# A change to a kernel

A Trainium2 kernel in Tile. Each change is traced through the code before it is run; then its result is given, and at the end why.

## The inputs

From the reference program:

~~~python
D_MODEL = 1024
BATCH = 1
SEQ = 1024
DEPTH = 1
GRID_W = 64
N_META = 16
EPS = 1e-6
NA_HEADS = 8
NA_HEAD_DIM = 64
NA_WIDTH = NA_HEADS * NA_HEAD_DIM
NA_WIN_H = 8
NA_WIN_W = 16
HG_HEADS = 4
HG_DK = 128
HG_DV = 128
HG_KDIM = HG_HEADS * HG_DK
HG_VDIM = HG_HEADS * HG_DV
HG_CHUNK = 16
D_FF = 4 * D_MODEL
IN_SPLIT = (NA_WIDTH, NA_WIDTH, NA_WIDTH,
            HG_KDIM, HG_KDIM, HG_KDIM, HG_VDIM, HG_VDIM,
            D_MODEL, D_MODEL)
IN_COLS = sum(IN_SPLIT)
kernel_name = "hybrid_natten_hgrn2_griffin_block"
_drawn_inputs = setup_inputs
def setup_inputs(seed: int = 0) -> dict:
    key = jax.random.key(seed)
    ks = jax.random.split(key, 14)
    f32 = jnp.float32
    nrm = lambda k, shape, s: jax.random.normal(k, shape, f32) * s
    return {
        "x": nrm(ks[0], (BATCH, SEQ, D_MODEL), 1.0),
        "meta_tokens": nrm(ks[1], (N_META, D_MODEL), 1.0),
        "w_in": nrm(ks[2], (DEPTH, D_MODEL, IN_COLS), D_MODEL ** -0.5),
        "w_na_out": nrm(ks[3], (DEPTH, NA_WIDTH, D_MODEL), NA_WIDTH ** -0.5),
        "w_hg_out": nrm(ks[4], (DEPTH, HG_VDIM, D_MODEL), HG_VDIM ** -0.5),
        "w_o": nrm(ks[5], (DEPTH, D_MODEL, D_MODEL), D_MODEL ** -0.5),
        "w_up": nrm(ks[6], (DEPTH, D_MODEL, D_FF), D_MODEL ** -0.5),
        "w_down": nrm(ks[7], (DEPTH, D_FF, D_MODEL), D_FF ** -0.5),
        "norm_mix": 1.0 + nrm(ks[8], (DEPTH, D_MODEL), 0.05),
        "norm_mlp": 1.0 + nrm(ks[9], (DEPTH, D_MODEL), 0.05),
        "norm_final": 1.0 + nrm(ks[10], (D_MODEL,), 0.05),
        "hg_norm": 1.0 + nrm(ks[11], (DEPTH, HG_VDIM), 0.05),
        "na_rpb": nrm(ks[12], (DEPTH, NA_HEADS, 2 * NA_WIN_H - 1, 2 * NA_WIN_W - 1), 0.1),
        "hg_lb_logits": nrm(ks[13], (2, DEPTH + 1, HG_KDIM), 0.5),
    }
def setup_inputs(seed=0):
    import zlib
    import numpy as np
    out = dict(_drawn_inputs(seed))
    spreads = {}
    factors = {'hg_norm': 3.246, 'na_rpb': 8.0, 'hg_lb_logits': 3.418}
    for name, (base, spread) in spreads.items():
        noise = np.random.default_rng([zlib.crc32(name.encode()), seed]).standard_normal(out[name].shape)
        drawn = base * np.exp(spread * noise) if base else spread * noise
        out[name] = __import__('jax').numpy.asarray(drawn.astype(out[name].dtype))
    for name, factor in factors.items():
        out[name] = (out[name] * factor).astype(out[name].dtype)
    return out
~~~

## The kernel

This version passes the check below. Parts that the changes do not touch are left out, as marked.

~~~python
from contextlib import ExitStack
import numpy as np
import concourse.bass as bass
import concourse.tile as tile
from concourse import mybir
from concourse.masks import make_identity
from concourse._compat import with_exitstack
F32 = mybir.dt.float32
F32R = mybir.dt.float32r
I32 = mybir.dt.int32
AF = mybir.ActivationFunctionType
ALU = mybir.AluOpType
AX = mybir.AxisListType
AP = bass.AP
PSUM = bass.MemoryType.PSUM
P = 128
D = 1024
KC = D // P
T = 1024
TH = 512
NM = 16
ROWS = 16
NSTRIP = 8
NPAIR = 4
NHG = 4
DFF = 4096
EPS = 1e-6
BIG = 1e30
C_QN, C_KN, C_VN, C_Q, C_ZF, C_ZB, C_I, C_G, C_GN, C_GH = (
    0, 512, 1024, 1536, 2048, 2560, 3072, 3584, 4096, 5120)
NLEV = 7
SW = P + NM
def fap(t, off, dims):
    while len(t.shape) > 2:
        t = t.rearrange("p a b -> p (a b)") if len(t.shape) == 3 else t.rearrange("p a b c -> p (a b c)")
    a = t[:, 0:1]
    return AP(a.tensor, a.offset + off, [list(a.ap[0])] + [list(d) for d in dims])
@with_exitstack
def layer(ctx: ExitStack, tc: tile.TileContext, x, meta, w_in, w_na, w_hg, w_o, w_up, w_dn,
          g_mix, g_mlp, g_fin, gain, bias, lbl, lmask, wmask, out):
    nc = tc.nc
    pe, act, dve, pool, sp = nc.tensor, nc.scalar, nc.vector, nc.gpsimd, nc.sync
    cp = ctx.enter_context(tc.tile_pool(name="cp", bufs=1))
    up_s, wps = ExitStack(), ExitStack()
    up = up_s.enter_context(tc.tile_pool(name="up", bufs=1))
    padp = ctx.enter_context(tc.tile_pool(name="padp", bufs=1, side="right"))
    padp.tile([P, 56], F32, name="pad")
    wp = wps.enter_context(tc.tile_pool(name="wp", bufs=2))
    banks = {"mm": ctx.enter_context(tc.tile_pool(name="ps_mm", bufs=2, space=PSUM))}
    ps_stack = ExitStack()
    mm_cycle = []
    def psum_pools(**bufs):
        ps_stack.close()
        mm_cycle[:] = ["mm"] * 2 + ["mx"] * bufs.get("mx", 0)
        for tag, n in bufs.items():
            banks[tag] = ps_stack.enter_context(
                tc.tile_pool(name=f"ps_{tag}", bufs=n, space=PSUM, reuse_waits="tile"))
    def bank(tag, name):
        return banks[tag].tile([P, 4, P], F32, tag=tag, name=name)
    ctx.callback(ps_stack.close)
    psum_pools(mx=1, a=3, b=2)
    ident = cp.tile([P, P], F32, name="ident")
    make_identity(nc, ident)
    half_c = cp.tile([P, 8], F32, name="half")
    pool.memset(half_c, -0.5)
    gain_sb = cp.tile([P, NHG], F32, name="gain_sb")
    lb_sb = cp.tile([P, 2, NHG], F32, name="lb_sb")
    oml_sb = cp.tile([P, 2, NHG], F32, name="oml_sb")
    def mm_tile(n=512, name="mm"):
        mm_cycle.append(mm_cycle.pop(0))
        return bank(mm_cycle[-1], name).rearrange("p a b -> p (a b)")[:, :n]
    def rsqrt_mean(dst, ssq, n, tmp):
        pool.tensor_scalar(tmp, ssq, 1.0 / n, EPS, op0=ALU.mult, op1=ALU.add)
        pool.tensor_tensor(dst, tmp, half_c[:tmp.shape[0], :tmp.shape[1]], op=ALU.pow)
    def split(hi, lo, src):
        act.copy(hi, src)
        dve.tensor_tensor(lo, src, hi.bitcast(F32), op=ALU.subtract)
    def norm_transpose(sp_pool, src, g_bc, dst, c0, n, nbuf):
        ssq = sp_pool.tile([P, 1], F32, tag="ssq", name="ssq", bufs=4)
        rs = sp_pool.tile([P, 1], F32, tag="rs", name="rs", bufs=4)
        tm = sp_pool.tile([P, 1], F32, tag="rtm", name="rtm", bufs=4)
        a = sp_pool.tile([P, D], F32, tag="na", name="na", bufs=nbuf)
# ... lines 83 to 85 left out
        for j in range(2):
            pt = bank("a", "pt")
            for k in range(4):
                pe.transpose(pt[:, k, :n], a[:n, (4 * j + k) * P:(4 * j + k + 1) * P], ident[:n, :n])
            hi = dst[0][:, 4 * j:4 * j + 4, c0:c0 + n]
            lo = dst[1][:, 4 * j:4 * j + 4, c0:c0 + n]
            act.copy(hi, pt[:, :, :n])
            dve.tensor_tensor(lo, pt[:, :, :n], hi.bitcast(F32), op=ALU.subtract)
    def load_block(src, kc, scale=None, eng=dve):
        raw = wp.tile([P, KC, P], F32, tag="raw", name="raw")
        hi = wp.tile([P, KC, P], F32R, tag="hi", name="hi")
        lo = wp.tile([P, KC, P], F32R, tag="lo", name="lo")
        sp.dma_start(raw[:, :kc], src.rearrange("(k p) c -> p k c", p=P))
        if scale is None:
            act.copy(hi[:, :kc], raw[:, :kc])
            eng.tensor_tensor(lo[:, :kc], raw[:, :kc], hi[:, :kc].bitcast(F32), op=ALU.subtract)
        else:
            act.mul(hi[:, :kc], raw[:, :kc], scale)
            dve.scalar_tensor_tensor(
# ... lines 105 to 107 left out
    def mm3(ps, lh, ll, rh, rl, first, last):
        pe.matmul(ps, lh, rh, start=first, stop=False)
        pe.matmul(ps, lh, rl, start=False, stop=False)
        pe.matmul(ps, ll, rh, start=False, stop=last)
    UW = (TH + 64, TH)
    def u_tiles(h, name):
        return [up.tile([P, KC, UW[h]], F32R, tag=f"u{h}{i}", name=f"{name}{h}{i}") for i in range(2)]
    aT = [u_tiles(h, "aT") for h in range(2)]
    with tc.tile_pool(name="p0", bufs=1) as p0:
        g_bc = p0.tile([P, D], F32, name="g_bc")
        xm = p0.tile([NM, D], F32, name="xm")
        xt = [p0.tile([P, D], F32, tag="xt", name="xt", bufs=8) for _ in range(8)]
        def load_x(i):
            sp.dma_start(xt[i], x[i * P:(i + 1) * P, :])
        load_x(0)
        sp.dma_start(xm, meta)
        sp.dma_start(g_bc, g_mix.rearrange("(o d) -> o d", o=1).broadcast_to([P, D]))
        load_x(1)
        load_x(2)
# ... lines 127 to 135 left out
        lt = p0.tile([P, 2, 2, NHG], F32, name="lt")
        sp.dma_start(lt.rearrange("p a b c -> p (a b c)"), lbl)
        mx = p0.tile([P, 2, NHG], F32, name="mx")
# ... lines 139 to 146 left out
    def proj(*args, **kw):
        for _ in proj_steps(*args, **kw):
            pass
    order = []
    for hd in range(NHG):
        if hd == 0:
            order += [C_ZF, C_ZB, C_Q]
        order.append(C_I + hd * P)
        if hd + 1 < NHG:
            order += [C_ZF + (hd + 1) * P, C_ZB + (hd + 1) * P]
        order.append(C_G + hd * P)
        if hd + 1 < NHG:
            order.append(C_Q + (hd + 1) * P)
    for p in range(NPAIR):
        order += [C_QN + p * P, C_KN + p * P, C_VN + p * P]
    def block_of(col):
        return early.pop(col, None) or load_block(w_in[:, col:col + P], KC, -0.125 if C_QN <= col < C_KN else None)
    def proj_steps(col, evac, meta_evac=None):
        hi, lo = block_of(col)
        if col in order[:-1]:
            nxt = order[order.index(col) + 1]
            if nxt not in early:
                early[nxt] = block_of(nxt)
        if meta_evac is not None:
            pieces = [(0, 0, 256, 0, 0), (0, 256, 256 + NM, 256, NM)]
        else:
            pieces = [(0, 0, TH, 0, 0)]
        pieces.append((1, 0, TH, TH, 0))
        for h, c0, n, t0, nm in pieces:
            ps = mm_tile(n)
            for k in range(KC):
                mm3(ps, hi[:, k], lo[:, k], aT[h][0][:, k, c0:c0 + n], aT[h][1][:, k, c0:c0 + n],
                    k == 0, k == KC - 1)
            if nm:
                meta_evac(ps[:, n - nm:])
            evac(ps[:, :n - nm], t0, n - nm)
            yield
    dramp = ctx.enter_context(tc.tile_pool(name="dramp", bufs=1, space=bass.MemoryType.DRAM))
    osp = [[dramp.tile([P, T], F32, name=f"osp{b}_{k}") for k in range(4)] for b in range(2)]
    gsp = [dramp.tile([P, T], F32, name=f"gsp{c}") for c in range(2 * KC)]
    tsp = {v: [dramp.tile([P, TH], F32, name=f"tsp_{v}_{k}") for k in range(4)] for v in ("t1", "t2", "t3", "t4")}
    def block_sums(k, tiles):
        def whole(h, kk):
            r = tiles()
            hi, lo = (t[:, kk, :TH].bitcast(F32) for t in aT[h])
            pool.tensor_tensor(r, hi, lo, op=ALU.add)
            return r
        def minus(v, r, a, b):
            pool.tensor_tensor(r, a, b, op=ALU.subtract)
            pool.dma_start(tsp[v][k], r)
# ... lines 197 to 203 left out
    def gates_of(hd, hp, tiles):
        T0 = hp.tile([P, 2, T], F32, tag="T0", name="T0")
        X0 = hp.tile([P, T], F32, tag="X0", name="X0")
        Y = hp.tile([P, T], F32, tag="Y", name="Y", bufs=2)
        fm = hp.tile([P, NM], F32, tag="fm", name="fm", bufs=2)
        km = hp.tile([P, NM], F32, tag="km", name="km", bufs=2)
        tiles += T0, X0, Y, fm, km
        def gate(d):
            lb = lb_sb[:, d, hd:hd + 1]
            oml = oml_sb[:, d, hd:hd + 1]
            def ev(ps, t0, n):
                sf, sn = (hp.tile([P, TH], F32, tag="gt", name=q, bufs=4) for q in ("sf", "sn"))
                act.activation(sf[:, :n], ps, AF.Sigmoid)
                act.activation(sn[:, :n], ps, AF.Sigmoid, scale=-1.0)
                dve.tensor_scalar(T0[:, 1 - d, t0:t0 + n], sf[:, :n], oml, lb, op0=ALU.mult, op1=ALU.add)
                for par in range(2):
                    dst = X0 if par == d else Y
                    dve.tensor_scalar(fap(dst, t0 + par, [[2, n // 2]]), fap(sn, par, [[2, n // 2]]), oml, None,
                                      op0=ALU.mult)
            def mev(ps):
                act.activation(fm, ps, AF.Sigmoid)
                act.activation(km, ps, AF.Sigmoid, scale=-1.0)
                dve.tensor_scalar(fm, fm, oml, lb, op0=ALU.mult, op1=ALU.add)
                dve.tensor_scalar(km, km, oml, None, op0=ALU.mult)
            return ev, (mev if d == 0 else None)
        zf = proj_steps(C_ZF + hd * P, *gate(0))
        zb = proj_steps(C_ZB + hd * P, *gate(1))
# ... lines 231 to 236 left out
    def hgrn(hd, hp, lmask_get, gates, more):
        T0, X0, Y, fm, km = gates
        def tmp(name):
            return hp.tile([P, TH], F32, tag="tmp", name=name, bufs=4)
        TL = [T0]
        n = T
        for lv in range(NLEV):
            TN = hp.tile([P, 2, n // 2], F32, tag=f"T{lv + 1}", name="TN")
            dve.tensor_tensor(TN.rearrange("p a b -> p (a b)"), fap(TL[-1], 0, [[2, n]]), fap(TL[-1], 1, [[2, n]]),
                               op=ALU.mult)
            TL.append(TN)
            n //= 2
        if last_g:
            proj(*last_g.pop())
        QQ = hp.tile([P, 2, T], F32, tag="QQ", name="QQ")
        qs = [hp.tile([P, TH], F32, tag="q", name="q", bufs=2) for _ in range(2)]
        def ev_q(ps, t0, n):
            h = t0 // TH
            act.activation(qs[h], ps, AF.Sigmoid)
            dve.tensor_tensor(qs[h], qs[h], ps, op=ALU.mult)
            q2 = fap(qs[h], 0, [[0, 2], [1, TH]])
            dve.tensor_tensor(QQ[:, :, t0:t0 + TH], T0[:, :, t0:t0 + TH], q2, op=ALU.mult)
        proj(C_Q + hd * P, ev_q)
        V = hp.tile([P, 8, P], F32, tag="V", name="V")
        Vm = hp.tile([NM, P], F32, tag="Vm", name="Vm")
        def ev_v(ps, t0, n):
            vt = tmp("vt")
            dve.tensor_copy(vt[:, :n], ps)
            pt = bank("b", "vpt")
            for j in range(n // P):
                pe.transpose(pt[:, j], vt[:, j * P:(j + 1) * P], ident)
            dve.tensor_copy(V[:, t0 // P:(t0 + n) // P], pt[:, :n // P])
        def mev_v(ps):
            vt = hp.tile([P, NM], F32, tag="vtm", name="vtm")
            act.copy(vt, ps)
            pt = bank("b", "vmpt")
            pe.transpose(pt[:NM, 0], vt, ident)
            act.copy(Vm, pt[:NM, 0])
        gs = hp.tile([P, T], F32, tag="gs", name="gs")
        def ev_g(ps, t0, n):
            act.activation(gs[:, t0:t0 + n], ps, AF.Sigmoid)
            dve.tensor_tensor(gs[:, t0:t0 + n], gs[:, t0:t0 + n], ps, op=ALU.mult)
        fill = proj_steps(C_I + hd * P, ev_v, mev_v)
        if hd == NHG - 1:
            more = proj_steps(C_G + hd * P, ev_g)
        else:
            last_g.append((C_G + hd * P, ev_g))
        def between(n=1):
            for _ in range(n):
                if next(fill, 0) == 0:
                    next(more, None)
        yield
        A = hp.tile([P, 8, P], F32, tag="A", name="A")
        lmask_sb = lmask_get()
        for hf in range(2):
            tb = hf * TH
            kd = tmp("kd")
            pool.tensor_tensor(kd, X0[:, tb:tb + TH], Y[:, tb:tb + TH], op=ALU.add)
            sc = bank("a", "sc")
            for c in range(4):
                pe.matmul(sc[:, c], kd[:, c * P:(c + 1) * P], qs[hf][:, c * P:(c + 1) * P], start=True, stop=True)
            act.copy(A[:, 4 * hf:4 * hf + 4], sc)
        X, h, n = X0, 1, T
        for lv in range(NLEV):
            scs = []
            TT = TL[lv]
            for hf in range(2):
                tb = hf * TH
                sc = bank("a", "sc")
                for c in range(4):
                    pe.matmul(sc[:, c], X[:, tb + c * P:tb + (c + 1) * P],
                              fap(QQ, tb + c * P, [[2 * h, P // (2 * h)], [T + h, 2], [1, h]]),
                              start=True, stop=True)
                scs.append(sc)
            between()
            Xn = hp.tile([P, T], F32, tag="X", name="X", bufs=3)
            if lv < NLEV - 1:
                g = n // 4
                mid, mid3, ends = [[4 * h, g], [1, 2 * h]], [[4 * h, g], [h, 2], [1, h]], [[4 * h, g], [3 * h, 2], [1, h]]
                dve.tensor_copy(fap(Xn, h, mid), fap(Y, h, mid))
                dve.tensor_tensor(fap(Xn, 0, ends), fap(X, 0, ends),
                                   fap(TT, n + 1, [[4, g], [1 - n, 2], [0, h]]), op=ALU.mult)
                pool.tensor_tensor(fap(Y, h, mid3), fap(X, h, mid3),
                                   fap(TT, 0, [[4, g], [n + 3, 2], [0, h]]), op=ALU.mult)
            else:
                b = n // 2
                hv = [[2 * h, b], [1, h]]
                KB = Xn
                KF = hp.tile([P, T], F32, tag="X", name="KF", bufs=3)
                act.copy(fap(KF, h, hv), fap(Y, h, hv))
                dve.tensor_tensor(fap(KF, 0, hv), fap(X, 0, hv), fap(TT, n + 1, [[2, b], [0, h]]), op=ALU.mult)
                act.copy(fap(KB, 0, hv), fap(Y, 0, hv))
                pool.tensor_tensor(fap(KB, h, hv), fap(X, h, hv), fap(TT, 0, [[2, b], [0, h]]), op=ALU.mult)
            for hf, sc in enumerate(scs):
                tb = hf * TH
                qa = fap(QQ, tb, [[2 * h, n // 4], [T + h, 2], [1, h]])
                dve.tensor_tensor(qa, qa, fap(TT, hf * n // 2 + 1, [[2, n // 4], [n - 1, 2], [0, h]]), op=ALU.mult)
                dve.copy_predicated(A[:, 4 * hf:4 * hf + 4],
                                    lmask_sb[:, lv:lv + 1, :].broadcast_to([P, 4, P]), sc)
            X, h, n = Xn, 2 * h, n // 2
        TC = TL[-1]
        between()
        tl, n, h = fm, NM, 1
        while h < NM:
            pool.tensor_tensor(fap(km, 0, [[2 * h, n // 2], [1, h]]), fap(km, 0, [[2 * h, n // 2], [1, h]]),
                               fap(tl, 1, [[2, n // 2], [0, h]]), op=ALU.mult)
            if n > 2:
                t2 = hp.tile([P, 8], F32, tag="tm", name="tm", bufs=3)
                pool.tensor_tensor(t2[:, :n // 2], fap(tl, 0, [[2, n // 2]]), fap(tl, 1, [[2, n // 2]]), op=ALU.mult)
                tl = t2
            n //= 2
            h *= 2
        kmT = hp.tile([NM, P], F32, tag="kmT", name="kmT")
        pt = bank("b", "kmpt")
        pe.transpose(pt[:NM, 0], km, ident)
        act.copy(kmT, pt[:NM, 0])
        SF = hp.tile([P, 8, P], F32, tag="SF", name="SF")
        SB = hp.tile([P, 8, P], F32, tag="SB", name="SB")
        pu = bank("b", "pum")
        pe.matmul(pu[:, 0], kmT, Vm, start=True, stop=True)
        act.copy(SF[:, 0], pu[:, 0])
        for src, hf, order in ((KF, 0, range(4)), (KB, 1, range(3, -1, -1)), (KF, 1, range(4)),
                               (KB, 0, range(3, -1, -1))):
            pt = bank("a", "kpt")
            for c in order:
                pe.transpose(pt[:, c], src[:, hf * TH + c * P:hf * TH + (c + 1) * P], ident)
            kt = hp.tile([P, 4, P], F32, tag="KT", name="KT", bufs=2)
            dve.tensor_copy(kt, pt)
            pu = bank("b", "pu")
            for c in order:
                g = 4 * hf + c
                if g == (7 if src is KF else 0):
                    continue
                pe.matmul(pu[:, c], kt[:, c], V[:, g], start=True, stop=True)
                if src is KF:
                    dve.scalar_tensor_tensor(SF[:, g + 1], SF[:, g], TC[:, 1, g:g + 1], pu[:, c],
                                             op0=ALU.mult, op1=ALU.add)
                elif g == 7:
                    act.copy(SB[:, 6], pu[:, c])
                else:
                    dve.scalar_tensor_tensor(SB[:, g - 1], SB[:, g], TC[:, 0, g:g + 1], pu[:, c],
                                             op0=ALU.mult, op1=ALU.add)
        pos = {}
        for hf in (1, 0):
            po = pos[hf] = bank("b", "po")
            for c in range(3, -1, -1):
                g = 4 * hf + c
                pe.matmul(po[:, c], A[:, g], V[:, g], start=True, stop=False)
                pe.matmul(po[:, c], QQ[:, 1, g * P:(g + 1) * P], SF[:, g], start=False, stop=(g == 7))
                if g < 7:
                    pe.matmul(po[:, c], QQ[:, 0, g * P:(g + 1) * P], SB[:, g], start=False, stop=True)
        list(more)
        yield
        for hf in (1, 0):
            po = pos[hf]
            sq = tmp("sq").rearrange("p (c v) -> p c v", v=P)
            act.activation(sq, po, AF.Square)
            ss = hp.tile([P, 4], F32, tag="ss", name="ss", bufs=2)
            dve.tensor_reduce(ss, sq, axis=AX.X, op=ALU.add)
            st = hp.tile([P, 4], F32, tag="st", name="st", bufs=2)
            rs = hp.tile([P, 4], F32, tag="hrs", name="hrs", bufs=2)
            rsqrt_mean(rs, ss, P, st)
            on = tmp("on").rearrange("p (c v) -> p c v", v=P)
            dve.tensor_tensor(on, po, fap(rs, 0, [[1, 4], [0, P]]), op=ALU.mult)
            pt = bank("a", "opt")
            for c in range(4):
                pe.transpose(pt[:, c], on[:, c], ident)
            ot = hp.tile([P, TH], F32, tag="ot", name="ot", bufs=2)
            dve.scalar_tensor_tensor(ot, pt.rearrange("p c t -> p (c t)"),
                                     gain_sb[:, hd:hd + 1], gs[:, hf * TH:(hf + 1) * TH],
                                     op0=ALU.mult, op1=ALU.mult)
            sp.dma_start(osp[0][hd][:, hf * TH:(hf + 1) * TH], ot)
    with tc.tile_pool(name="hp", bufs=1, reuse_waits="tile") as hp:
        lm = []
        def lmask_get():
            if not lm:
                lm.append(hp.tile([P, NLEV, P], I32, name="lmask_sb"))
                sp.dma_start(lm[0].rearrange("p l t -> p (l t)"), lmask)
            return lm[0]
        tiles = [[] for _ in range(NHG + 1)]
        ahead = [gates_of(hd, hp, tiles[hd]) for hd in range(NHG)] + [iter(())]
        list(ahead[0])
        prev = None
        for hd in range(NHG):
            cur = hgrn(hd, hp, lmask_get, tiles[hd], ahead[hd + 1])
            next(cur)
            if prev is not None:
                list(prev)
            next(cur)
# ... lines 426 to 428 left out
    gfp = gfs.enter_context(tc.tile_pool(name="gfp", bufs=1, side="right", reuse_waits="tile"))
    psum_pools(mx=1, s=2, t=2, b=1)
    with (tc.tile_pool(name="npr", bufs=1, side="right", reuse_waits="tile") as npr,
          tc.tile_pool(name="np", bufs=1, reuse_waits="tile") as npl):
        QX = [npl.tile([P, 8, P], F32R, name=f"QX{i}") for i in range(2)]
        KS = [npl.tile([P, 8, SW], F32R, name=f"KS{i}") for i in range(2)]
        KL = [npl.tile([P, 8, SW], F32R, name=f"KL{i}") for i in range(2)]
        vT = npl.tile([P, 9, P], F32, name="vT")
        V = npr.tile([P, 9, 2, P], F32R, name="Vn")
        pool.memset(KL[0][64:128].bitcast(F32), 0.0)
        pool.memset(KL[1][0:64].bitcast(F32), 0.0)
        pool.memset(vT[:, 8], 0.0)
        def strips(t, p0, t0, n, w=None):
            a = t[p0:p0 + 64, 0:8, t0 // 8:(t0 + n) // 8]
            return a.rearrange("p s (r c) -> p s r c", c=8)
        def grid(ps, p0):
            return ps[p0:p0 + 64].rearrange("p (r s c) -> p s r c", s=8, c=8)
        for p in range(NPAIR):
            NB = npl.tile([P, 2, 1024], F32, tag="NB", name="NB")
            for i in range(2):
                bs = npl.tile([P, TH], F32, tag="bs", name="bs", bufs=3)[:, :384]
                sp.dma_start(bs, bias[:, (2 * p + i) * 384:(2 * p + i + 1) * 384])
                sp.dma_start(NB[:, i, :1008], wmask)
                for o, j0, m in ((0, 0, 3), (432, 1, 2), (720, 0, 2)):
                    a = NB[:, i, o:o + m * SW].rearrange("p (j c) -> p j c", c=SW)[:, :, :P]
                    pool.tensor_tensor(a, a, bs[:, j0 * P:(j0 + m) * P].rearrange("p (j c) -> p j c", c=P),
                                       op=ALU.subtract)
            def ev_q(ps, t0, n):
                for i in range(2):
                    b = 64 * i
                    hi = strips(QX[i], b, t0, n)
                    act.copy(hi, grid(ps, b))
                    dve.tensor_tensor(strips(QX[i], 64 - b, t0, n), grid(ps, b), hi.bitcast(F32), op=ALU.subtract)
            proj(C_QN + p * P, ev_q)
            def ev_k(ps, t0, n):
                for i in range(2):
                    b = 64 * i
                    hi = strips(KS[i], b, t0, n)
                    act.copy(hi, grid(ps, b))
                    act.copy(strips(KS[i], 64 - b, t0, n), grid(ps, b))
                    dve.tensor_tensor(strips(KL[i], b, t0, n), grid(ps, b), hi.bitcast(F32), op=ALU.subtract)
            def mev_k(ps):
                for i in range(2):
                    b = 64 * i
                    m = ps[b:b + 64].unsqueeze(1).broadcast_to([64, 8, NM])
                    hi = KS[i][b:b + 64, :, P:]
                    act.copy(hi, m)
                    act.copy(KS[i][64 - b:128 - b, :, P:], m)
                    dve.tensor_tensor(KL[i][b:b + 64, :, P:], m, hi.bitcast(F32), op=ALU.subtract)
            proj(C_KN + p * P, ev_k, mev_k)
            def ev_vn(ps, t0, n):
                for i in range(2):
                    act.copy(strips(vT, 64 * i, t0, n), grid(ps, 64 * i))
            def mev_vn(ps):
                act.copy(vT[:, 8, P - NM:], ps)
            proj(C_VN + p * P, ev_vn, mev_vn)
            for b in (0, 4, 8):
                pt = bank("t", "vpt")
                m = min(4, 9 - b)
                for j in range(m):
                    pe.transpose(pt[:, j], vT[:, b + j], ident)
                src = pt[:, :m].rearrange("p j (i d) -> p j i d", i=2)
                act.copy(V[:, b:b + m, :, :64], src)
                dve.tensor_tensor(V[:, b:b + m, :, 64:], src, V[:, b:b + m, :, :64].bitcast(F32), op=ALU.subtract)
            block_sums(p, lambda: npl.tile([P, TH], F32, tag="bs", name="rt", bufs=3))
            po = {}
            OT = npr.tile([P, T], F32, tag="OT", name="OT")
            def scores(s, i):
                js = [j for j in (s - 1, s, s + 1) if 0 <= j < 8]
                w = len(js) * SW
                o = 432 if s == 0 else 720 if s == 7 else 0
                sc = bank("s", "nsc").rearrange("p a b -> p (a b)")
                ksl = KS[i][:, js[0]:js[-1] + 1].rearrange("p s c -> p (s c)")
                kll = KL[i][:, js[0]:js[-1] + 1].rearrange("p s c -> p (s c)")
                pe.matmul(sc[:, :w], QX[i][:, s], ksl, start=True, stop=False)
                pe.matmul(sc[:, :w], QX[i][:, s], kll, start=False, stop=True)
                pr = npr.tile([P, 432], F32, tag="pr", name="pr", bufs=5)
                mn = npr.tile([P, 1], F32, tag="mn", name="mn", bufs=4)
                sm = npr.tile([P, 1], F32, tag="sm", name="sm", bufs=4)
                rc = npr.tile([P, 1], F32, tag="rc", name="rc", bufs=4)
                dve.tensor_tensor_reduce(out=pr[:, :w], in0=sc[:, :w], in1=NB[:, i, o:o + w], scale=1.0,
                                         scalar=3.0e38, op0=ALU.add, op1=ALU.min, accum_out=mn)
                act.activation(pr[:, :w], pr[:, :w], AF.Exp, bias=mn, scale=-1.0, accum_out=sm)
                dve.reciprocal(rc, sm)
                dve.tensor_scalar(pr[:, :w], pr[:, :w], rc, None, op0=ALU.mult)
                return js, pr
            def values(s, i, js, pr):
                g, e = divmod(s, 4)
                if e == 0:
                    po[i] = [npr.tile([P, 22, P], F32R, tag=f"PT{q}", name=f"PT{q}") for q in range(2)]
                PH, PL = po[i]
                m = len(js)
                pt = bank("t", "ppt")
                for k in range(m):
                    pe.transpose(pt[:, k], pr[:, k * SW:k * SW + P], ident)
# ... lines 524 to 526 left out
                if s < 7:
                    runs = [(0, m + 1, b0)]
                else:
                    runs = [(0, m, b0), (m, 1, 4 * e + 9)]
                for k, n, b in runs:
                    hi = PH[:, b:b + 3 * n - 2:3]
                    act.copy(hi, pt[:, k:k + n])
                    dve.tensor_tensor(PL[:, b:b + 3 * n - 2:3], pt[:, k:k + n], hi.bitcast(F32), op=ALU.subtract)
                if e < 3:
                    return
                ov = bank("b", "pov")
                pe.matmul(ov, V[:, 8, i], PH[:, 9:22:4], start=True, stop=False)
                for a in range(-1, 5):
                    j = 4 * g + a
                    if 0 <= j < 8:
# ... lines 542 to 545 left out
                        pe.matmul(ov[:64, e0:e0 + ne], V[:, j, i, :64], PL[:, b:b + ne], start=False, stop=False)
                pe.matmul(ov, V[:, 8, i], PL[:, 9:22:4], start=False, stop=True)
                low = npr.tile([64, 4, P], F32, tag="low", name="low")
                dve.tensor_copy(low, ov[64:])
# ... lines 550 to 554 left out
            for st in steps:
                pend.append((*st, *scores(*st)))
                if len(pend) > 2:
                    values(*pend.pop(0))
# ... lines 559 to 561 left out
    def winograd(eng, a11, a12, a21, a22, s1, s2, s3, s4):
        eng.tensor_tensor(s1, a21, a22, op=ALU.add)
        eng.tensor_tensor(s2, s1, a11, op=ALU.subtract)
        eng.tensor_tensor(s3, a11, a21, op=ALU.subtract)
        eng.tensor_tensor(s4, a12, s2, op=ALU.subtract)
    def chain(ps, lhs, rhs, first):
        for k in range(4):
            c = slice(k * P, (k + 1) * P)
            pe.matmul(ps, lhs[0][:, c], rhs[0][:, k], start=first and k == 0, stop=False, skip_group_check=True)
            pe.matmul(ps, lhs[0][:, c], rhs[1][:, k], start=False, stop=False, skip_group_check=True)
            pe.matmul(ps, lhs[1][:, c], rhs[0][:, k], start=False, stop=k == 3, skip_group_check=True)
    def up_bank(t):
        return bank(t, t).rearrange("p a b -> p (a b)")
    NG = KC
    aV = {"b11": [t[:, :4, :TH] for t in aT[0]], "b21": [t[:, 4:, :TH] for t in aT[0]],
          "t2": [t[:, :4] for t in aT[1]], "b22": [t[:, 4:] for t in aT[1]]}
    g1 = {m: gfp.tile([P, TH], F32, name=f"g1_{m}") for m in reversed(range(NG))}
    def gate_col(c):
        return (C_GH if c < KC else C_GN) + (c % KC) * P
    def flat(t):
        return t.rearrange("p k c -> p (k c)")
    def gate_out(c, h, t, src):
        act.activation(t, src, AF.Sigmoid)
        act.dma_start(gsp[c][:, h * TH:(h + 1) * TH], t)
    def first_gates(ms):
        blocks, ps = [], []
        for m in ms:
            hi, lo = load_block(w_in[:, gate_col(2 * m):gate_col(2 * m) + P], KC)
            blocks.append([[flat(t)[:, q * TH:(q + 1) * TH] for t in (hi, lo)] for q in range(2)])
        for m, b in zip(ms, blocks):
            ps.append(mm_tile())
            chain(ps[-1], b[0], aV["b11"], True)
            act.copy(g1[m], ps[-1])
        for m, b, p in zip(ms, blocks, ps):
            chain(p, b[1], aV["b21"], False)
            gate_out(2 * m, 0, gfp.tile([P, TH], F32, tag="go", name="go", bufs=2), p)
# ... lines 598 to 601 left out
    gp = gps.enter_context(tc.tile_pool(name="gp", bufs=1, reuse_waits="tile"))
    gpr = gps.enter_context(tc.tile_pool(name="gpr", bufs=1, side="right", reuse_waits="tile"))
    def g_tile(tag, n, dt=F32, bufs=1):
        return gp.tile([P, n], dt, tag=tag, name=tag, bufs=bufs)
    def second_operand(v):
        for k in range(4):
            t = g_tile("gv", TH, bufs=5)
            if v not in aV:
                aV[v] = [gpr.tile([P, 4, TH], F32R, name=f"a{v}{q}") for q in range(2)]
            sp.dma_start(t, tsp[v][k])
            split(aV[v][0][:, k], aV[v][1][:, k], t)
    w_turn = [0]
    def gate_weights(src):
        w_turn[0] ^= 1
        n = src.shape[1]
        hi, lo = (wp.tile([P, KC, P], F32R, tag=t, name=t) if w_turn[0] else
                  gp.tile([P, KC, P], F32R, tag=t, name=t, bufs=2) for t in ("hi", "lo"))
        hi, lo = flat(hi)[:, :n], flat(lo)[:, :n]
        split(hi, lo, src)
        return [[t[:, q:q + TH] for t in (hi, lo)] for q in range(0, n, TH)]
    def gate_sums(m):
        raw = []
        for q in range(2):
            t = (wp.tile([P, KC, P], F32, tag="raw", name="raw") if m % 2 else
                 gp.tile([P, KC, P], F32, tag="raw", name="raw", bufs=2))
# ... lines 627 to 632 left out
        W = {}
# ... lines 634 to 637 left out
    def gate_pair(m, W, before):
        pb, pc = up_bank("pb"), up_bank("pc")
        p3 = gpr.tile([P, TH], F32, tag="p3", name="p3", bufs=2)
# ... lines 641 to 654 left out
        def last():
            chain(pb, W["a22"], aV["t4"], False)
            dve.tensor_tensor(u2, pb, g1[m], op=ALU.add)
            gate_out(2 * m + 1, 0, u2, u2)
# ... lines 659 to 661 left out
    W = gate_sums(0)
# ... lines 663 to 665 left out
    for m in range(NG):
        last = gate_pair(m, W, last)
        if m + 1 < NG:
            W = gate_sums(m + 1)
# ... lines 670 to 674 left out
    mixp = mixs.enter_context(tc.tile_pool(name="mixp", bufs=1, reuse_waits="tile"))
    sgp = mixs.enter_context(tc.tile_pool(name="sgp", bufs=4, reuse_waits="tile"))
    osrc = [u_tiles(br, "o") for br in range(2)]
    mix = mixp.tile([P, KC, T], F32, name="mix")
    def branch_operand(br):
        for k in range(4):
            raw = wp.tile([P, KC, P], F32, tag="raw", name="raw")
            sp.dma_start(flat(raw), osp[br][k])
            split(*(t[:, 2 * k:2 * k + 2, :TH] for t in osrc[br]), raw.rearrange("p (h a) b -> p h (a b)", h=2))
    branch_operand(0)
    for br, wsrc in enumerate((w_hg, w_na)):
        for jj in range(0, KC, 2):
            raw, hi, lo = (flat(wp.tile([P, KC, P], dt, tag=t, name=t))
# ... lines 688 to 693 left out
            for j in (jj, jj + 1):
                sg = sgp.tile([P, T], F32, tag="sg", name="sg")
# ... lines 696 to 710 left out
    for h in (1, 0):
        hrp = hresp[h].enter_context(tc.tile_pool(name=f"hrp{h}", bufs=1, side="right", reuse_waits="tile"))
        hres[4 * h:4 * h + 4] = [hrp.tile([P, D], F32, name=f"hres{i}") for i in range(4 * h, 4 * h + 4)]
    wos = ExitStack()
    wrp = wos.enter_context(tc.tile_pool(name="wrp", bufs=4, side="right", reuse_waits="tile"))
    def row_tile(tag, pool_, **kw):
        return pool_.tile([P, D], F32R, tag=tag, name=tag, **kw)
    def load_rows(src, hi, lo, n):
        raw = wp.tile([P, KC, P], F32, tag="raw", name="raw").rearrange("p a b -> p (a b)")
        sp.dma_start(raw.rearrange("p (k c) -> p k c", k=n), src.rearrange("(k p) c -> p k c", p=P))
        split(hi, lo, raw)
        return hi, lo
# ... lines 723 to 730 left out
    wrp1 = wos1.enter_context(tc.tile_pool(name="wrp1", bufs=4, reuse_waits="tile"))
# ... lines 732 to 735 left out
    def wo_rows(i, hc):
        pm = mm_tile()
        h, t = i // 4, (i % 4) * P
        for k in range(KC):
            hi, lo = wo[hc][k // 2]
            c = slice((k % 2) * TH, (k % 2 + 1) * TH)
            mm3(pm, mT[h][0][:, k, t:t + P], mT[h][1][:, k, t:t + P], hi[:, c], lo[:, c], k == 0, k == KC - 1)
        dst = hres[i][:, hc * TH:(hc + 1) * TH]
        dve.tensor_tensor(dst, dst, pm, op=ALU.add)
# ... lines 745 to 747 left out
    NP = DFF // (2 * P)
    hsp = [dramp.tile([P, D], F32, name=f"hsp{i}") for i in range(8)]
    usp = [[dramp.tile([P, 2, TH], F32, name=f"usp{v}_{m}") for m in range(NP if v < 3 else NP // 2)]
           for v in range(4)]
    rows_ = ExitStack()
    rowp = rows_.enter_context(tc.tile_pool(name="rowp", bufs=1, side="right", reuse_waits="tile"))
    g2 = rowp.tile([P, D], F32, name="g2")
    sp.dma_start(g2, g_mlp.rearrange("(o d) -> o d", o=1).broadcast_to([P, D]))
    def norm_row(i, dst):
        ssq = rowp.tile([P, 1], F32, tag="ssq", name="ssq", bufs=4)
        rs = rowp.tile([P, 1], F32, tag="rs", name="rs", bufs=4)
        tm = rowp.tile([P, 1], F32, tag="rtm", name="rtm", bufs=4)
        junk = dst
        if dst is hres[i]:
            junk = rowp.tile([P, D], F32, tag="na", name="junk", bufs=2)
        act.dma_start(hsp[i], hres[i])
        act.activation(junk, hres[i], AF.Square, accum_out=ssq)
        rsqrt_mean(rs, ssq, D, tm)
        dve.scalar_tensor_tensor(dst, hres[i], rs, g2, op0=ALU.mult, op1=ALU.mult)
        return dst
    def to_variant(tag, src, var, j):
        pt = bank(tag, "pt") if tag else mm_tile().rearrange("p (a b) -> p a b", a=4)
        for k in range(4):
            pe.transpose(pt[:, k], src[:, k * P:(k + 1) * P], ident)
        hi = var[0][:, :, j * P:(j + 1) * P]
        act.copy(hi, pt)
        dve.tensor_tensor(var[1][:, :, j * P:(j + 1) * P], pt, hi.bitcast(F32), op=ALU.subtract)
# ... lines 775 to 789 left out
    nvp = nvs.enter_context(tc.tile_pool(name="nvp", bufs=1, reuse_waits="tile"))
    for v in ("t1", "t3", "t4"):
        nV[v] = [nvp.tile([P, 4, TH], F32R, name=f"n{v}{q}") for q in range(2)]
    psum_pools(pa=2, a=4)
    ups = ExitStack()
    upa = ups.enter_context(tc.tile_pool(name="upa", bufs=1, reuse_waits="tile"))
    upw = ups.enter_context(tc.tile_pool(name="upw", bufs=1, reuse_waits="tile"))
    EARLY = 3
    def a_tile(pool_, tag, dt=F32, bufs=1, n=TH):
        return pool_.tile([P, n], dt, tag=tag, name=tag, bufs=bufs)
    w_pools = [upw]
    def weights(src):
        w_pools.append(w_pools.pop(0))
        hi, lo = (a_tile(w_pools[-1], t, F32R, 4) for t in ("wh", "wl"))
        v = (lambda t: t.rearrange("p (k c) -> p k c", c=P)) if len(src.shape) == 3 else (lambda t: t)
        act.copy(v(hi), src)
        dve.tensor_tensor(v(lo), src, v(hi).bitcast(F32), op=ALU.subtract)
        return hi, lo
    def relu2(dst, src):
        act.activation(dst, src, AF.Relu)
        act.activation(dst, dst, AF.Square)
    def first_tiles():
        return a_tile(upa, "p1", bufs=EARLY), a_tile(upa, "u11", bufs=EARLY)
    def first_products(w11, w12, between=lambda: None, tiles=None):
        p1, u11 = tiles or first_tiles()
        pa = up_bank("pa")
        chain(pa, w11, nV["b11"], True)
        act.copy(p1, pa)
        between()
        chain(pa, w12, nV["b21"], False)
        relu2(u11, pa)
        return p1, u11
    def second_half():
        for j in range(4):
            a = norm_row(j + 4, rowp.tile([P, D], F32, tag="na", name="na", bufs=2))
            b = {"b11": hres[j][:, :TH], "b21": hres[j][:, TH:], "b12": a[:, :TH], "b22": a[:, TH:]}
            for v in ("t1", "t2", "t3", "t4"):
                b[v] = rowp.tile([P, TH], F32, tag=v, name=v)
# ... lines 828 to 835 left out
    def prepare_some(n):
        for _ in range(n):
            next(prep, None)
    first_of, first_w = {}, {}
    def first_weights(m):
        raw = a_tile(upw, "sx", bufs=2, n=D).rearrange("p (k c) -> p k c", c=P)
        sp.dma_start(raw, w_up[:, 2 * m * P:(2 * m + 1) * P].rearrange("(k p) c -> p k c", p=P))
        first_w[m] = weights(raw[:, :4]), weights(raw[:, 4:])
# ... lines 844 to 856 left out
    rawp = ups.enter_context(tc.tile_pool(name="rawp", bufs=1, side="right", reuse_waits="tile"))
    upb = ups.enter_context(tc.tile_pool(name="upb", bufs=1, reuse_waits="tile"))
    w_pools.append(upb)
    def raw_tile():
        return rawp.tile([P, KC, 2 * P], F32, tag="raw", name="raw", bufs=2)
    def last_product(m, W, pb, p1, U, S):
        chain(pb, W["a22"], nV["t4"], False)
        dve.tensor_tensor(U[2], pb, p1, op=ALU.add)
        relu2(U[2], U[2])
        last = m == NP - 1
        (dve if last else pool).tensor_tensor(S[3], U[2], S[1], op=ALU.subtract)
        (act if last else sp).dma_start(usp[0][m][:, 1], U[2])
        (pool if last else sp).dma_start(usp[3][m // 2][:, m % 2], S[3])
    held = []
    for m in range(NP):
        raw = raw_tile()
        sp.dma_start(raw, w_up[:, 2 * m * P:(2 * m + 2) * P].rearrange("(k p) c -> p k c", p=P))
        A = {"a11": raw[:, :4, :P], "a12": raw[:, 4:, :P], "a21": raw[:, :4, P:], "a22": raw[:, 4:, P:]}
# ... lines 875 to 878 left out
        W = {}
# ... lines 880 to 884 left out
        def third():
            for q in held:
                last_product(*q)
            held.clear()
            chain(pc, W["s4"], nV["b22"], True)
            act.copy(p3, pc)
# ... lines 891 to 895 left out
        U = [u11] + [a_tile(upb, "uv", bufs=6) for _ in range(3)]
# ... lines 897 to 907 left out
        S = [a_tile(upb, "us", bufs=4) for _ in range(4)]
        eng, qu, qs = (dve, act, pool) if last else (pool, sp, sp)
# ... lines 910 to 921 left out
    def mm_pair(ps, a, b, q, j, first, last):
        for n in range(3):
            pe.matmul(ps, a[n == 2][:, q, j * P:(j + 1) * P], b[n == 1][:, q],
                      start=first and n == 0, stop=last and n == 2, skip_group_check=True)
    def down_banks(n):
        return [[up_bank(t) for t in ts] for ts in (("mm", "mm", "pa", "pa"), ("pc", "pc", "pb", "pb"))[:n]]
# ... lines 928 to 936 left out
    fp = ctx.enter_context(tc.tile_pool(name="fp", bufs=1, reuse_waits="tile"))
    def half(tag, dt=F32, bufs=1, name=None):
        return fp.tile([P, TH], dt, tag=tag, name=name or tag, bufs=bufs)
    def two(tag, dt=F32, bufs=1):
        return fp.tile([P, 2, TH], dt, tag=tag, name=tag, bufs=bufs)
# ... lines 942 to 944 left out
    HRES = [(0, 0), (1, 0), (2, 0), (3, 0), (0, 1), (1, 1), (2, 1), (3, 1),
            (4, 1), (5, 1), (6, 1), (7, 1), (4, 0), (5, 0), (6, 0), (7, 0)]
    def w_rows(m, hc):
        return w_dn[2 * m * P:(2 * m + 2) * P, hc * TH:(hc + 1) * TH].rearrange("(k p) c -> p k c", p=P)
    def w3(m):
        if m not in W3:
            W3[m] = fp.tile([P, 3, TH], F32, name=f"w3_{m}")
        return W3[m]
    def load_w2(m):
        sp.dma_start(w3(m)[:, 1:3], w_rows(m, 1))
    def load_hres(n):
        i, hc = HRES[n]
        acc[i, hc] = half(f"b11_{n}", name="hr")
        sp.dma_start(acc[i, hc], hsp[i][:, hc * TH:(hc + 1) * TH])
    def split2(srcs):
        hi, lo = two("dh", F32R, 4), two("dl", F32R, 4)
        if isinstance(srcs, tuple):
            for q in range(2):
                split(hi[:, q], lo[:, q], srcs[q])
        else:
            split(hi, lo, srcs)
        return hi, lo
    def load_w1(m):
        B11[m] = half(f"b11_{m}")
        sp.dma_start(B11[m], w_dn[2 * m * P:(2 * m + 1) * P, :TH])
        sp.dma_start(w3(m)[:, 0], w_dn[(2 * m + 1) * P:(2 * m + 2) * P, :TH])
# ... lines 971 to 989 left out
    def prepare(ps_, m, u):
# ... lines 991 to 998 left out
        elif ps_ == 2:
            w = w3(m)
            dve.tensor_tensor(w[:, 1], w[:, 2], w[:, 1], op=ALU.subtract)
            b = w[:, 0:2]
        else:
            b = w3(2 * m)[:, 2], w3(2 * m + 1)[:, 2]
        return split2(u), split2(b)
    def multiply(ps_, m, banks_, ab):
        a, b = ab
        for q in range(2):
            for j in range(4):
                mm_pair(banks_[q][j], a, b, q, j, m == 0, m == NP - 1)
    g3 = fp.tile([P, D], F32, name="g3")
    q1 = [half("q1", bufs=4) for _ in range(4)]
    c5 = [half("c5", bufs=4) for _ in range(4)]
    def square(i, hc):
        if (i, "ssq") not in acc:
            acc[i, "ssq"] = fp.tile([P, 2], F32, tag="fsq", name="fsq", bufs=8)
        junk = half("junk", bufs=2)
        act.activation(junk, acc[i, hc], AF.Square, scale=1.0 / 32, accum_out=acc[i, "ssq"][:, hc:hc + 1])
    def finish(i):
        ssq = acc[i, "ssq"]
        rs = fp.tile([P, 1], F32, tag="rs", name="rs", bufs=4)
        tm = fp.tile([P, 1], F32, tag="rtm", name="rtm", bufs=4)
        pool.tensor_scalar(tm, ssq[:, 0:1], ssq[:, 1:2], EPS, op0=ALU.add, op1=ALU.add)
        pool.tensor_tensor(rs, tm, half_c[:, :1], op=ALU.pow)
        for hc in range(2):
            y = acc[i, hc]
            dve.scalar_tensor_tensor(y, y, rs, g3[:, hc * TH:(hc + 1) * TH], op0=ALU.mult, op1=ALU.mult)
            sp.dma_start(out[i * P:(i + 1) * P, hc * TH:(hc + 1) * TH], y)
    def after(ps_, bk):
        for j in range(4):
            if ps_ == 0:
                act.copy(q1[j], bk[0][j])
                dve.tensor_tensor(c5[j], bk[1][j], q1[j], op=ALU.add)
            elif ps_ == 1:
                act.copy(c5[j], bk[1][j])
                dve.tensor_tensor(q1[j], q1[j], bk[0][j], op=ALU.add)
            elif ps_ == 2:
                dve.tensor_tensor(acc[j + 4, 0], acc[j + 4, 0], bk[0][j], op=ALU.add)
                dve.tensor_tensor(q1[j], q1[j], bk[1][j], op=ALU.add)
    def side(ps_, m):
# ... lines 1041 to 1043 left out
        if ps_ == 2 and 4 <= m < 12:
            j = m // 2 - 2
            if m % 2 == 0:
                pool.tensor_tensor(acc[j, 1], acc[j, 1], c5[j], op=ALU.add)
                pool.tensor_tensor(acc[j + 4, 1], acc[j + 4, 1], c5[j], op=ALU.add)
            else:
                pool.tensor_tensor(acc[j, 1], acc[j, 1], q1[j], op=ALU.add)
                square(j, 0)
# ... lines 1052 to 1060 left out
    with tc.manual_schedule(engines={sp.engine, dve.engine, act.engine, pool.engine}):
        us = {n: fetch(*steps[n]) for n in (1, 2)}
        ready = prepare(*steps[1], us.pop(1))
        sp.dma_start(g3, g_fin.rearrange("(o d) -> o d", o=1).broadcast_to([P, D]))
        tail = None
        bk = bk0
        for n, (p_, m) in enumerate(steps):
            if n == 0:
                continue
# ... lines 1070 to 1074 left out
            if m == 0:
                bk = down_banks(2 if p_ < 3 else 1)
            if p_ < 3:
                multiply(p_, m, bk, cur)
                if m == NP - 1:
                    after(p_, bk)
            elif m < NP // 2 - 2:
                a, b = cur
                for q in range(2):
                    for j in range(4):
                        mm_pair(bk[0][j], a, b, q, j, m == 0 and q == 0, False)
            elif tail is None:
                tail = cur
            else:
                for j in range(4):
                    for e, (a, b) in enumerate((tail, cur)):
                        for q in range(2):
                            mm_pair(bk[0][j], a, b, q, j, False, e == 1 and q == 1)
# ... lines 1093 to 1098 left out
def host_arrays(inputs):
    a = {k: np.asarray(v) for k, v in inputs.items()}
    q = np.arange(P)
    r, ci = q // 8, q % 8
    j = np.arange(384)
    js, r2, cj = j // P - 1, (j % P) // 8, j % 8
    dr = np.clip(r2[None, :] - r[:, None] + 7, 0, 14)
    dc = 8 * js[None, :] + cj[None, :] - ci[:, None] + 15
    bias = np.ascontiguousarray(a["na_rpb"][0][:, dr, dc].transpose(1, 0, 2)).reshape(P, 8 * 384)
    lbl = a["hg_lb_logits"].reshape(2, 2, NHG, P).transpose(3, 0, 1, 2).reshape(P, 16)
    s = np.arange(P)
    xr = s[:, None] ^ s[None, :]
    lmask = np.stack([((xr >> l) == 1) for l in range(NLEV)], 1).astype(np.int32).reshape(P, NLEV * P)
    rs = np.clip(r - 4, 0, 8)
    okr = (r2[None, :] >= rs[:, None]) & (r2[None, :] < rs[:, None] + 8)
    rel = 8 * js[None, :] + cj[None, :] - ci[:, None]
    okc = (rel >= -8) & (rel < 8)
    def variant(parts, centre, cols):
        m = np.full((P, len(parts), SW), BIG, np.float32)
        for n, k in enumerate(parts):
            ok = okr[:, k * P:(k + 1) * P]
            if cols:
                ok = ok & okc[:, k * P:(k + 1) * P]
            m[:, n, :P][ok] = 0.0
            if n == centre:
                m[:, n, P:] = 0.0
        return m.reshape(P, -1)
    wmask = np.concatenate([variant([0, 1, 2], 1, True), variant([1, 2], 0, False), variant([0, 1], 1, False)], 1)
    return dict(
        x=a["x"][0], meta=a["meta_tokens"], w_in=a["w_in"][0], w_na=a["w_na_out"][0], w_hg=a["w_hg_out"][0],
        w_o=a["w_o"][0], w_up=a["w_up"][0], w_dn=a["w_down"][0], g_mix=a["norm_mix"][0], g_mlp=a["norm_mlp"][0],
        g_fin=a["norm_final"], gain=a["hg_norm"][0].reshape(NHG, P).T, bias=bias, lbl=lbl,
        lmask=lmask, wmask=wmask)
def kernel(**inputs):
    import concourse.bacc as _bacc
# ... lines 1134 to 1136 left out
    for name, a in host_arrays(inputs).items():
        a = np.ascontiguousarray(a)
        arrays[f"in_{name}"] = a
        args[name] = nc.dram_tensor(f"in_{name}", a.shape, mybir.dt.from_np(a.dtype), kind="ExternalInput").ap()
    args["out"] = nc.dram_tensor("out_0", (T, D), F32, kind="ExternalOutput").ap()
    with tile.TileContext(nc) as tc:
        layer(tc, **args)
    r = _run(nc, [arrays], core_ids=[0])
    return r.results[0]["out_0"].reshape(1, T, D)
~~~

## The check

Each version is built for the chip and then run in the instruction-level simulator with its race detector on. The run must end, and the outputs must be finite and agree with the reference within bounds. A version can fail by a data race, a semaphore race, a deadlock, NaN or inf, wrong values, a read of memory that it has not written, or a refusal by the build. The simulator fills memory that was never written with NaN and refuses most reads of bytes that still belong to an earlier tile. Tile gives a tile its slot at its first write; tiles of one tag take their slots in the order in which the code first writes them, while other ready work may be reordered; a deadlock over slots is found when the kernel is built.

## Change 1, to the kernel above

~~~diff
--- before.py
+++ after.py
@@ -304,9 +304,16 @@
                 tb = hf * TH
                 sc = bank("a", "sc")
                 for c in range(4):
-                    pe.matmul(sc[:, c], X[:, tb + c * P:tb + (c + 1) * P],
+                    if h > 16:
+                        pe.matmul(sc[:, c], X[:, tb + c * P:tb + (c + 1) * P],
                               fap(QQ, tb + c * P, [[2 * h, P // (2 * h)], [T + h, 2], [1, h]]),
                               start=True, stop=True)
+                    else:
+                        for i in range(4):
+                            t0 = tb + c * P + 32 * i
+                            pe.matmul(sc[32 * i:32 * i + 32, c, 32 * i:32 * i + 32], X[:, t0:t0 + 32],
+                              fap(QQ, t0, [[2 * h, 32 // (2 * h)], [T + h, 2], [1, h]]),
+                              start=True, stop=True, tile_position=(0, 32 * i))
                 scs.append(sc)
             between()
             Xn = hp.tile([P, T], F32, tag="X", name="X", bufs=3)
~~~

### Trace

1. The single hunk lies in the level loop of `hgrn`. For `h > 16` the full matmul `sc[:, c]` (128×128) stays. For `h <= 16` it becomes four matmuls into `sc[32*i:32*i+32, c, 32*i:32*i+32]`, with stationary `X[:, t0:t0+32]`, moving `fap(QQ, t0, [[2*h, 32//(2*h)], [T+h, 2], [1, h]])`, and `tile_position=(0, 32*i)`. It touches PSUM tag "a" (3 banks), `X0`/`X` and `QQ`. No tile, tag or semaphore is added.

2. Levels: `h` starts at 1 and doubles, so lv 0..6 give h = 1, 2, 4, 8, 16, 32, 64. Levels 0 to 4 take the new branch, and levels 5 and 6 keep the old one.

3. Moving operand size. The count is `32//(2h) * 2 * h`. For h=1 it is 16·2·1 = 32, for h=4 it is 4·2·4 = 32, and for h=16 it is 1·2·16 = 32, matching the 32 output columns. The old pattern starts a group every 2h elements from `tb + c*P`. Old column 32i begins group 32i/(2h), at offset 32i, which is `t0`. The new columns are therefore the old columns 32i..32i+31.

4. Bounds at the last trip: hf=1, c=3, i=3 gives t0 = 512+384+96 = 992, so `X[:, 992:1024]`. For h=16 the largest `QQ` offset is 992 + 1040 + 15 = 2047, the last of 2·1024 elements. For h=1 it is 992 + 30 + 1025 = 2047. Both reads stay inside.

5. Legality. The Trainium skill, "TensorE: Matmul & The Clock Gate", requires the row position to match the operands' start partition and the column position to match the output's start partition, at 0/32/64/96. The operands start at partition 0 with K=128. The outputs start at 0, 32, 64, 96 and match `(0, 32*i)`. All four are column tiles of one row position, which may share a bank.

6. Written-bits. Every matmul has `start=True, stop=True`, and nothing accumulates in `sc`. By the Trainium skill, "PSUM — Partial Sum Buffer", such a matmul clears bits over the bank in its quadrant but leaves the data. Block (c=1, i=0) thus does not disturb block (c=0, i=0).

7. Are the needed values present? The mask is `(xr >> l) == 1` with `xr = s ^ t`. For l ≤ 4 this gives xr < 32, so s and t share a 32-block. At l=4, xr is 16..31, and at l=5, xr is 32..63, which crosses blocks and keeps the full matmul. Every selected element is written, so the arithmetic of `A` would be unchanged.

8. What does the consumer read? The line is `dve.copy_predicated(A[:, 4*hf:4*hf+4], lmask_sb[:, lv:lv+1, :].broadcast_to([P, 4, P]), sc)`. Its source operand is the whole tile `sc`, [128, 4, 128], which is 512 fp32 columns on every partition. The mask decides which elements of `A` are written, while the source access pattern still covers everything.

9. Who writes those bytes under this tile? `sc = bank("a", "sc")` is a new tile on each trip of `hf`. At lv=0, hf=0, partitions 0..31 get columns 0..31 of each c, which is 128 of 512 columns. Partitions 96..127 get columns 96..127 of each c. Per partition 512 of 2048 bytes are written, and 1536 are not. No memset or other write to `sc` lies between the matmuls and `copy_predicated`, and `between()` only advances projection generators on their own tiles.

10. Whose bytes are the remaining ones? Tag "a" has 3 banks and was used earlier by `pt` in `norm_transpose` (eight full-width `pt[:, k, :n]` sets or more) and by the two fully written `sc` tiles of the `kd` loop just before. The unwritten three quarters still belong to such an earlier tile. The simulator refuses most reads of bytes that belong to an earlier tile, so the first `copy_predicated`, at hd=0, lv=0, hf=0, reads `sc[0:32, 0, 32:128]` and the like without ownership.

11. Ordering and slots. The tile sequence of tag "a" is unchanged, and two `sc` tiles are live in 3 banks. Tile orders the DVE read after all sixteen PE writes of the tile, and the new tile's first write waits for the earlier tile's release. Neither a race nor a slot cycle arises. The neighbouring PE matmuls from `between()` use the "mm", "mx" and "b" banks.

12. Weighing. Values, bounds and tile positions check out. A build refusal of the tiled fp32 matmul has no support in the printed lines. The whole-tile read of a quarter-written `sc` occurs on every schedule, and the stale contents are finite and masked away, so NaN or wrong values would not come first. The forecast is a refused read of another tile's PSUM bytes at the first `copy_predicated`.

Verdict before the run: it reads memory that it has not written, or goes out of bounds (chance of passing: 14 in 100).

### Result

The version read memory that it had not written, or went out of bounds.

~~~text
RuntimeError: Attempt to read data for psum tensor sc_661 (id: 28) accessed memory that's potentially conflicting with
  - pt_321 (line 59, id: 18)
~~~

## Trying a fix

Steps 8 to 10 found it: `sc_661` (id 28) is the tile whose unwritten columns `copy_predicated` reads, while `pt_321` (id 18, line 59) still owns those bytes. The repair must read only the written 32×32 diagonal blocks at `h <= 16`; a memset would add needless writes.

~~~diff
--- before.py
+++ after.py
@@ -339,6 +339,9 @@
                 qa = fap(QQ, tb, [[2 * h, n // 4], [T + h, 2], [1, h]])
                 dve.tensor_tensor(qa, qa, fap(TT, hf * n // 2 + 1, [[2, n // 4], [n - 1, 2], [0, h]]), op=ALU.mult)
-                dve.copy_predicated(A[:, 4 * hf:4 * hf + 4],
-                                    lmask_sb[:, lv:lv + 1, :].broadcast_to([P, 4, P]), sc)
+                w = P if h > 16 else 32
+                for r in range(0, P, w):
+                    dve.copy_predicated(A[r:r + w, 4 * hf:4 * hf + 4, r:r + w],
+                                        lmask_sb[r:r + w, lv:lv + 1, r:r + w].broadcast_to([w, 4, w]),
+                                        sc[r:r + w, :, r:r + w])
             X, h, n = Xn, 2 * h, n // 2
         TC = TL[-1]
~~~

Each narrow copy reads exactly the four blocks written on its partitions, and masks for levels 0 to 4 select nothing outside them. Levels 5 and 6 keep the full copy. Mask, destination and source start in one quadrant. Forty `copy_predicated` instructions replace ten per head, without new storage. The remaining risk is a refusal of the sliced broadcast or a fault in the narrow matmuls hidden so far; a pass is likely. Chance of passing: 85 in 100.

The patched version passed the check.

The passing run confirms that reading only the written blocks closes the fault, and that the sliced mask broadcast and the narrow matmuls are accepted; the patched version was not run on a chip. The patch cures the fault and keeps all of the change. It gives up the single masked copy per half at levels 0 to 4, which becomes four.

## Why change 1 failed

The rule comes from the check: most reads of bytes that still belong to an earlier tile are refused, and the message shows that the mask does not exempt them. In the original kernel the four matmuls into `sc[:, c]` together covered all 512 columns.

Only the checker objects (chip not run): the mask selects written elements alone, and the Trainium skill, "PSUM — Partial Sum Buffer", says unwritten bytes keep their old data and stay readable.

The trace in hindsight. Steps 8 to 10 decided the case and hold. The counts of steps 3, 4, 7 and 9 recompute. Step 10 left the earlier owner open between `pt` and the `kd` loop's `sc`; the message names a `pt`. The pass of the patched version, which keeps the tiled matmuls as they were, bears out steps 3 to 7 and the absence of a race or slot cycle in step 11. Step 10's count of `pt` sets rested on the left-out calls of `norm_transpose`, and the claims on `between()` in steps 9 and 11 rested partly on left-out lines of `gates_of`. Step 12's "stale contents are finite" was a guess.

To carry over. When a matmul into a fresh PSUM tile is narrowed to sub-blocks, compare the written region with the full source pattern of every reader of that tile, a masked `copy_predicated` included.
